# A change to a kernel

A Trainium2 kernel in Tile for eight cores. Each change is traced through the code before it is run; then its result is given, and at the end why.

## The inputs

From the reference program:

~~~python
D_MODEL = 1024
BATCH = 1
SEQ = 1024
DEPTH = 2
GRID_W = 64
EPS = 1e-6
ROPE_THETA = 10000.0
Q_BLOCK = 128
MLA_HEADS = 6
MLA_NOPE = 64
MLA_ROPE = 32
MLA_V = 64
MLA_QK = MLA_NOPE + MLA_ROPE
Q_LORA = 256
KV_LORA = 128
MLA_WIDTH = MLA_HEADS * MLA_V
NA_HEADS = 6
NA_DIM = 64
NA_WIDTH = NA_HEADS * NA_DIM
NA_KR_MAX = 8
NA_KC = 16
DIFF_HEADS = 4
DIFF_QK = 32
DIFF_V = 2 * DIFF_QK
DIFF_WIDTH = DIFF_HEADS * DIFF_V
MIX_WIDTH = MLA_WIDTH + NA_WIDTH + DIFF_WIDTH
IN_SIZES = (Q_LORA, KV_LORA, MLA_ROPE, 3 * NA_WIDTH, 3 * DIFF_WIDTH, MLA_WIDTH, NA_WIDTH, DIFF_WIDTH)
N_IN = sum(IN_SIZES)
IN_SPLITS = tuple(sum(IN_SIZES[:i + 1]) for i in range(len(IN_SIZES) - 1))
kernel_name = "hybrid_mla_natten_diff_encoder"
_drawn_inputs = setup_float32
def setup_float32(seed: int = 0) -> dict:
    key = jax.random.key(0)
    ks = jax.random.split(key, 24)
    f32 = jnp.float32
    L = DEPTH
    def nrm(k, shape, s):
        return jax.random.normal(k, shape, f32) * s
    def gain(k, shape):
        return 1.0 + 0.05 * jax.random.normal(k, shape, f32)
    return {
        "x": jax.random.normal(ks[0], (BATCH, SEQ, D_MODEL), f32),
        "c": jax.random.normal(ks[1], (BATCH, D_MODEL), f32),
        "ada_w": nrm(ks[2], (L, D_MODEL, 3 * D_MODEL), 0.5 * D_MODEL ** -0.5),
        "ada_b": nrm(ks[3], (L, 3 * D_MODEL), 0.02),
        "norm_g": gain(ks[4], (L, D_MODEL)),
        "w_in": nrm(ks[5], (L, D_MODEL, N_IN), D_MODEL ** -0.5),
        "q_lat_g": gain(ks[6], (L, Q_LORA)),
        "w_uq": nrm(ks[7], (L, Q_LORA, MLA_HEADS * MLA_QK), Q_LORA ** -0.5),
        "kv_lat_g": gain(ks[8], (L, KV_LORA)),
        "w_ukv": nrm(ks[9], (L, KV_LORA, MLA_HEADS * (MLA_NOPE + MLA_V)), KV_LORA ** -0.5),
        "mla_q_g": gain(ks[10], (L, MLA_QK)),
        "mla_k_g": gain(ks[11], (L, MLA_QK)),
        "na_q_g": gain(ks[12], (L, NA_DIM)),
        "na_k_g": gain(ks[13], (L, NA_DIM)),
        "na_rpb": nrm(ks[14], (L, NA_HEADS, 2 * NA_KR_MAX - 1, 2 * NA_KC - 1), 0.1),
        "diff_q_g": gain(ks[15], (L, DIFF_QK)),
        "diff_k_g": gain(ks[16], (L, DIFF_QK)),
        "lam_q1": nrm(ks[17], (L, DIFF_QK), 0.1),
        "lam_k1": nrm(ks[18], (L, DIFF_QK), 0.1),
        "lam_q2": nrm(ks[19], (L, DIFF_QK), 0.1),
        "lam_k2": nrm(ks[20], (L, DIFF_QK), 0.1),
        "subln_g": gain(ks[21], (L, DIFF_V)),
        "w_out": nrm(ks[22], (L, MIX_WIDTH, D_MODEL), MIX_WIDTH ** -0.5),
    }
def setup_float32(seed=0):
    import zlib
    import numpy as np
    out = dict(_drawn_inputs(seed))
    spreads = {}
    factors = {'ada_b': 4.734,
     'norm_g': 7.898,
     'q_lat_g': 8.0,
     'w_uq': 4.107,
     'kv_lat_g': 8.0,
     'mla_q_g': 8.0,
     'mla_k_g': 8.0,
     'na_q_g': 8.0,
     'na_k_g': 8.0,
     'na_rpb': 8.0,
     'diff_q_g': 8.0,
     'diff_k_g': 8.0,
     'lam_q1': 8.0,
     'lam_k1': 8.0,
     'lam_q2': 8.0,
     'lam_k2': 8.0,
     'subln_g': 8.0}
    for name, (base, spread) in spreads.items():
        noise = np.random.default_rng([zlib.crc32(name.encode()), seed]).standard_normal(out[name].shape)
        drawn = base * np.exp(spread * noise) if base else spread * noise
        out[name] = __import__('jax').numpy.asarray(drawn.astype(out[name].dtype))
    for name, factor in factors.items():
        out[name] = (out[name] * factor).astype(out[name].dtype)
    return out
def setup_inputs():
    return {k: jnp.asarray(v).astype(jnp.bfloat16) for k, v in setup_float32(0).items()}
~~~

## The kernel

This version passes the check below. Parts that the changes do not touch are left out, as marked.

~~~python
import math
import ml_dtypes
import numpy as np
import concourse.bass as bass
from concourse import mybir
from concourse.expressions import smax, smin
F32 = mybir.dt.float32
F16 = mybir.dt.float16
BF = mybir.dt.bfloat16
AF = mybir.ActivationFunctionType
ALU = mybir.AluOpType
AX = mybir.AxisListType
ET = mybir.EngineType
EPS = 1e-6
GROUP = [list(range(8))]
def input_shard_spec():
    a = ("core_a", "core_b", "hbm")
    return {"x": (None, a, None), "ada_w": (None, None, a), "ada_b": (None, a)}
def _mask_table():
    m = np.full((8, 128, 5, 128), -1e30, np.float32)
    p = np.arange(128)
    for c in range(8):
# ... lines 23 to 44 left out
    rope = np.concatenate([co, co, -si, si], axis=1).astype(np.float32)
# ... lines 46 to 52 left out
def kernel(tc, ins, outs):
    nc = tc.nc
    out = outs[0]
    V, A, G, PE, SP = nc.vector, nc.scalar, nc.gpsimd, nc.tensor, nc.sync
# ... lines 57 to 65 left out
    rp_d = [nc.dram_tensor(f"rpad{l}", [94, 127], BF) for l in range(2)]
    scr_d = nc.dram_tensor("scratch", [4, 8], F16)
    gn_d = nc.dram_tensor("gath_na", [8, 128, 1158], F16)
# ... lines 69 to 74 left out
    with st:
        cp = st.enter_context(tc.tile_pool(name="const", bufs=1))
        wk = st.enter_context(tc.tile_pool(name="work", bufs=1))
        gp = st.enter_context(tc.tile_pool(name="gath", bufs=1))
        ps = st.enter_context(tc.psum_pool(name="ps", bufs=1))
        st.enter_context(tc.manual_schedule(engines={ET.SP}))
        def pS(shape=(128, 512), dt=F32, name="pS"):
            return ps.tile(list(shape), dt, name=name, tag="s", bufs=3)
        def pT(shape=(128, 512), dt=F32, name="pT"):
            return ps.tile(list(shape), dt, name=name, tag="t", bufs=3)
        def small(shape, dt=F32, name="sm"):
            return ps.tile(list(shape), dt, name=name, tag="sm", bufs=2)
        def tl(shape, dt=F32, name="t", tag=None, bufs=1):
            return wk.tile(list(shape), dt, name=name, tag=tag or name, bufs=bufs)
        def bc(ap, shape):
            return ap.broadcast_to(list(shape))
        vrow = cp.tile([22, 128], BF, name="vrow")
        A.dma_start(vrow[0:8, :], ins["c"][0].rearrange("(k p) -> k p", p=128))
        identb = cp.tile([128, 128], BF, name="identb")
        SP.dma_start(identb[:], identb_d[:, :])
        A.dma_start(vrow[8:14, :], ins["ada_b"].rearrange("l (k p) -> (l k) p", p=128))
        x_tok = cp.tile([128, 1024], BF, name="x_tok")
        SP.dma_start(x_tok[:], ins["x"][0])
        A.dma_start(vrow[14:22, :], ins["norm_g"][0].rearrange("(k p) -> k p", p=128))
        def load_ada(l):
            t = tl([128, 8, 384], BF, name=f"ada{l}", tag="wD" if l == 0 else "bt")
            SP.dma_start(t[:], ins["ada_w"][l].rearrange("(k p) n -> p k n", p=128))
            return t
        ada = {0: load_ada(0)}
        sel = cp.tile([6, 384], F16, name="sel")
        SP.dma_start(sel[:], sel_d[:, :])
        ident16 = cp.tile([128, 128], F16, name="ident16")
        SP.dma_start(ident16[:], ident16_d[:, :])
        ident32 = cp.tile([128, 128], F32, name="ident32")
        SP.dma_start(ident32[:], ident_d[:, :])
        WG = {"A": (1824, 2336), "B": (0, 416), "C": (800, 1568), "D": (416, 800), "E": (1568, 1824), "F": (2336, 3360)}
        def load_w(l, g):
            a, b = WG[g]
            t = tl([128, 8, b - a], BF, name=f"w{g}{l}", tag=f"w{g}")
            src = ins["w_in"][l].rearrange("(k p) n -> p k n", p=128)[:, :, a:b]
            if b - a > 512:
                m = (b - a) // 2
                SP.dma_start(t[:, :, 0:m], src[:, :, 0:m])
                SP.dma_start(t[:, :, m:], src[:, :, m:])
            else:
                SP.dma_start(t[:], src)
            return t
        def load_wout(l):
            t = tl([128, 8, 1024], BF, name=f"wout{l}", tag="wF")
            src = ins["w_out"][l].rearrange("(k p) n -> p k n", p=128)
            SP.dma_start(t[:, 4:8], src[:, 4:8])
            SP.dma_start(t[:, 0:4], src[:, 0:4])
            return t
        def load_lat(l):
            ukv = tl([128, 768], BF, name=f"ukv{l}", tag="ukv")
            SP.dma_start(ukv[:], ins["w_ukv"][l])
            uq = tl([128, 2, 576], BF, name=f"uq{l}", tag="uq")
            SP.dma_start(uq[:], ins["w_uq"][l].rearrange("(k p) n -> p k n", p=128))
            return uq, ukv
        grow = tl([1, 2, 576], BF, name="grow", tag="r", bufs=2)
        go = {"mla_q_g": 0, "mla_k_g": 96, "na_q_g": 192, "na_k_g": 256, "diff_q_g": 320, "diff_k_g": 352, "subln_g": 384,
              "lam_q1": 448, "lam_k1": 480, "lam_q2": 512, "lam_k2": 544}
        rope = cp.tile([128, 64], F32, name="rope")
        G.dma_start(rope[:], rope_d[bass.ds(pid * 128, 128), :])
        for nm in ("diff_k_g", "mla_k_g", "diff_q_g", "mla_q_g", "na_k_g", "na_q_g"):
            n = ins[nm].shape[-1]
            G.dma_start(grow[0:1, :, go[nm]:go[nm] + n], ins[nm].rearrange("(a l) n -> a l n", a=1))
        W = {0: {}, 1: {}}
        ng = {}
        W[0]["A"] = load_w(0, "A")
        onesb = cp.tile([1, 128], BF, name="onesb")
        V.memset(onesb[:], 1.0)
        eps = cp.tile([128, 1], F32, name="eps")
# ... lines 148 to 150 left out
        vec = cp.tile([128, 22], F32, name="vec")
        V.tensor_copy(vec[:], pv_[:])
        sc = cp.tile([128, 8], F32, name="sc")
        sc2 = cp.tile([128, 8, 2], F16, name="sc2")
        A.activation(sc[:], vec[:, 0:8], AF.Exp, scale=-1.0)
        V.tensor_scalar(sc[:], sc[:], 1e30, 1.0, ALU.min, ALU.add)
        V.reciprocal(sc[:], sc[:])
        V.tensor_tensor(sc[:], sc[:], vec[:, 0:8], ALU.mult)
        V.tensor_copy(sc2[:, :, 0], sc[:])
        V.tensor_tensor(sc2[:, :, 1], sc[:], sc2[:, :, 0], ALU.subtract)
        modg = {}
        def mod_exchange(l):
            modg[l] = tl([6, 8, 128], F16, name=f"modg{l}", tag="modg")
            pm = small([128, 3, 2], name="pmod")
            for q in range(3):
                for k in range(8):
                    PE.matmul(pm[:, q, :], ada[l][:, k, q * 128:(q + 1) * 128], sc2[:, k, :], start=(k == 0), stop=(k == 7))
            mc = tl([128, 3], name="mc")
            V.tensor_tensor(mc[:], pm[:, :, 0], vec[:, 8 + 3 * l:11 + 3 * l], ALU.add)
            V.tensor_tensor(mc[:], mc[:], pm[:, :, 1], ALU.add)
            m2 = tl([128, 3, 2], F16, name="m2")
            V.tensor_copy(m2[:, :, 0], mc[:])
            V.tensor_tensor(m2[:, :, 1], mc[:], m2[:, :, 0], ALU.subtract)
            pmt = small([6, 128], F16, name="pmodT")
            PE.transpose(pmt[:], m2[:].rearrange("p q t -> p (q t)"), ident16[:])
            modr = tl([6, 128], F16, name="modr")
            V.tensor_copy(modr[:], pmt[:])
            with tc.collective(replica_groups=GROUP, shared_outs=[modg[l][:]], sems=1) as c_:
                inc = c_.remote_dma_broadcast_einops(modg[l][:], modr[:], remote_sem=c_.sems[0], repeat="R p f -> S p R f")
                c_.wait_inc(c_.sems[0], inc, acquire=[modg[l][:]])
        def mod_bc(dst, l, which, half):
            for i in range(4):
                r_, q = divmod(8 * which + 4 * half + i, 3)
                PE.matmul(dst[:, i * 128:(i + 1) * 128], sel[:, q * 128:(q + 1) * 128], modg[l][:, r_, :], start=True, stop=True)
        def rstd(ss, name, bias=None, newton=False):
            n = ss.shape[-1]
            r = tl([128, n], name=name, tag="rs", bufs=6)
            A.activation(r[:], ss, AF.Ln, bias=eps[:] if bias is None else bias)
            A.activation(r[:], r[:], AF.Exp, scale=-0.5)
            if newton:
                m = tl([128, n], name=name + "m", tag="rsm", bufs=4)
                a = tl([128, n], name=name + "a", tag="rsa", bufs=4)
                G.tensor_scalar(m[:], ss, EPS if bias is None else bias, 0.5, ALU.add, ALU.mult)
                G.tensor_tensor(a[:], r[:], r[:], ALU.mult)
                G.tensor_tensor(a[:], a[:], m[:], ALU.mult)
                G.tensor_scalar(a[:], a[:], -1.0, 1.5, ALU.mult, ALU.add)
                G.tensor_tensor(r[:], r[:], a[:], ALU.mult)
            return r
        def w4(name):
            return tl([128, 1024], name=name, tag="w4", bufs=2)
        mod_exchange(0)
        SP.dma_start(scr_d[0:1, 0:1], modg[0][0:1, 0, 0:1])
        junk = tl([128, 1024], BF, name="junk", tag="hlT")
        xss = tl([128, 1], name="xss")
        A.activation(junk[:], x_tok[:], AF.Square, scale=1.0 / 32, accum_out=xss[:])
        xr = rstd(xss[:], "xr", newton=True)
        xn = w4("xn")
        xnT = tl([128, 1024], name="xnT", tag="x1")
        for a in range(2):
            s_ = slice(a * 512, (a + 1) * 512)
            V.tensor_scalar(xn[:, s_], x_tok[:, s_], xr[:], None, ALU.mult)
            pt = pS(name="pxT")
            for k in range(4):
                c0 = a * 512 + k * 128
                PE.transpose(pt[:, k * 128:(k + 1) * 128], xn[:, c0:c0 + 128], ident32[:])
            (A.copy if a else V.tensor_copy)(xnT[:, s_], pt[:])
        W[0]["E"] = load_w(0, "E")
        rt_ = {}
        for l in range(2):
            rt_[l] = cp.tile([94, 31], BF, name=f"rpt{l}")
            V.memset(rt_[l][:], 0.0)
            SP.dma_start(rt_[l][2:92, :], ins["na_rpb"][l].rearrange("h d u -> (h d) u"))
        W[0]["B"] = load_w(0, "B")
        latg = cp.tile([128, 2, 384], BF, name="latg")
        def load_latg(l):
            SP.dma_start(latg[:, l, 256:384], ins["kv_lat_g"][l:l + 1, :].broadcast_to([128, 128]))
            SP.dma_start(latg[:, l, 0:256], ins["q_lat_g"][l:l + 1, :].broadcast_to([128, 256]))
        load_latg(0)
        W[0]["uq"], W[0]["ukv"] = load_lat(0)
        W[0]["C"] = load_w(0, "C")
        W[0]["D"] = load_w(0, "D")
        ada[1] = load_ada(1)
        mask = cp.tile([128, 640], BF, name="mask")
        G.dma_start(mask[:], mask_d[bass.ds(pid, 1), :, :].rearrange("a p n -> (a p) n"))
        for nm in ("subln_g", "lam_q1", "lam_k1", "lam_q2", "lam_k2"):
            n = ins[nm].shape[-1]
            G.dma_start(grow[0:1, :, go[nm]:go[nm] + n], ins[nm].rearrange("(a l) n -> a l n", a=1))
        flip = cp.tile([128, 128], BF, name="flip")
        SP.dma_start(flip[:], flip_d[:, :])
        seln = cp.tile([128, 768], F16, name="seln")
        SP.dma_start(seln[:], seln_d[:, :])
        mt = cp.tile([128, 8, 98], F16, name="mt")
        G.memset(mt[:], 0.0)
        mTn = [cp.tile([128, 128], F16, name=f"mTn{i}") for i in range(2)]
        for t in mTn:
            G.memset(t[:], 0.0)
        gb, RT, neglam, lam_init = [], [], [], []
        for l in range(2):
            g_ = cp.tile([128, 576], BF, name=f"gb{l}")
            for a, b in ((0, 512), (512, 576)):
                pg = pT(name="pg")
                PE.matmul(pg[:, 0:b - a], onesb[:], grow[0:1, l, a:b], start=True, stop=True)
                A.copy(g_[:, a:b], pg[:, 0:b - a])
            gb.append(g_)
            rt = {}
            for nm, o in (("dk", 352), ("dq", 320), ("mk", 160), ("mq", 64)):
                c_ = cp.tile([128, 64], F32, name=f"rt_{nm}{l}")
                G.tensor_tensor(c_[:, 0:32], g_[:, o:o + 32], rope[:, 0:32], ALU.mult)
                G.tensor_tensor(c_[:, 32:48], g_[:, o + 16:o + 32], rope[:, 32:48], ALU.mult)
                G.tensor_tensor(c_[:, 48:64], g_[:, o:o + 16], rope[:, 48:64], ALU.mult)
                rt[nm] = c_
            RT.append(rt)
            lv = cp.tile([128, 64], F32, name=f"lv{l}")
            ls = cp.tile([128, 2], F32, name=f"ls{l}")
            G.tensor_tensor(lv[:, 0:32], g_[:, 448:480], g_[:, 480:512], ALU.mult)
            G.tensor_tensor(lv[:, 32:64], g_[:, 512:544], g_[:, 544:576], ALU.mult)
            V.tensor_reduce(ls[:], lv[:].rearrange("p (a n) -> p a n", a=2), AX.X, ALU.add)
            A.activation(ls[:], ls[:], AF.Exp)
            nl = cp.tile([128, 1], F32, name=f"nl{l}")
            li = 0.8 - 0.6 * math.exp(-0.3 * l)
            V.tensor_tensor(nl[:], ls[:, 1:2], ls[:, 0:1], ALU.subtract)
            V.tensor_scalar(nl[:], nl[:], -li, None, ALU.add)
            neglam.append(nl)
            lam_init.append(li)
        gd = gp.tile([128, 8, 1284], F16, name="gd")
        gm = gp.tile([128, 8, 1926], F16, name="gm")
        sd = gp.tile([128, 1284], F16, name="sd")
        sm_ = gp.tile([128, 1926], F16, name="sm_")
        sn = gp.tile([128, 1158], F16, name="sn")
# ... lines 280 to 283 left out
        G.memset(sm_[96:128, 0:1536], 64.0)
        for v_ in (sd_v, sm_v, sn_v):
            G.memset(v_[:, :, 64:65], 1.0)
        for l in range(2):
            rp_ = tl([94, 127], BF, name=f"rpp{l}")
            V.memset(rp_[:], 0.0)
            V.tensor_scalar(rp_[:, 48:79], rt_[l][:, ::-1], 8.0, None, ALU.mult)
            SP.dma_start(rp_d[l][:, :], rp_[:])
        def bias_table(l):
            bt = tl([128, 5, 6, 128], BF, name=f"bt{l}", tag="bt")
            for j in range(5):
                for kr in range(2):
                    for qr in range(2):
                        base = rp_d[l][bass.ds(dr0 + (2 * j + kr - qr), 1), :]
                        src = bass.AP(base.tensor, base.offset, [[1, 64], [15 * 127, 6], [1, 64]])
                        SP.dma_start(bt[kr * 64:(kr + 1) * 64, j, :, qr * 64:(qr + 1) * 64], src)
            for j in range(5):
                G.tensor_tensor(bt[:, j, :, :], bt[:, j, :, :],
                                bc(mask[:, j * 128:(j + 1) * 128].unsqueeze(1), [128, 6, 128]), ALU.add)
            return bt
        BT = {}
        def hT_pair(l):
            hhT = tl([128, 1024], F16, name=f"hhT{l}", tag="hhT")
            hlT = tl([128, 1024], F16, name=f"hlT{l}", tag="hlT") if l == 0 else None
            return hhT, hlT
        pmc = small([128, 24], name="pmc")
        for r_ in range(8):
            PE.matmul(pmc[:, 3 * r_:3 * r_ + 3], modg[0][:, r_, :], sel[:, ::128], start=True, stop=True)
        A0 = tl([128, 8], name="A0")
        B0 = tl([128, 8], name="B0")
        V.scalar_tensor_tensor(A0[:], pmc[:, 8:16], 1.0, vec[:, 14:22], ALU.add, ALU.mult)
        V.tensor_copy(B0[:], pmc[:, 0:8])
        hT0 = hT_pair(0)
        h32 = w4("h32")
        for k in range(8):
            c_ = slice(k * 128, (k + 1) * 128)
            (G if k % 4 == 3 else V).tensor_scalar(h32[:, c_], xnT[:, c_], A0[:, k:k + 1], B0[:, k:k + 1], ALU.mult, ALU.add)
            A.activation(hT0[0][:, c_], xnT[:, c_], AF.Identity, bias=B0[:, k:k + 1], scale=A0[:, k:k + 1])
            if k % 4 == 3:
                s_ = slice((k - 3) * 128, (k + 1) * 128)
                V.tensor_tensor(hT0[1][:, s_], h32[:, s_], hT0[0][:, s_], ALU.subtract)
        def layer(l, hT):
            w = W[l]
            two = l == 0
            hh, hl = hT
            g_ = gb[l]
            def proj(dst, wt, a, b, lo):
                lo = lo if two else 0
                for k in range(8):
                    PE.matmul(dst, hh[:, k * 128:(k + 1) * 128], wt[:, k, a:b], start=(k == 0), stop=(k == 7 and not lo))
                if lo:
                    for k in range(8):
                        PE.matmul(dst[:, 0:lo], hl[:, k * 128:(k + 1) * 128], wt[:, k, a:a + lo], start=False, stop=(k == 7))
            def sums(srcs, H, d, n, name):
                sq = tl([128, H, d], name="sq" + name, tag="sq")
                o = 0
                for s_ in srcs:
                    k = s_.shape[1]
                    A.activation(sq[:, o:o + k], s_, AF.Square, scale=n ** -0.5)
                    o += k
                ss = tl([128, H], name="ss" + name, tag="ss", bufs=4)
                V.tensor_reduce(ss[:], sq[:], AX.X, ALU.add)
                return ss
            def rope_raw(dst, src, tab, H, name, eng=V):
                u = tl([128, H, 32], name="ru" + name, tag="ru", bufs=2)
                v4 = src.rearrange("p h (a e) -> p h a e", a=2)
                eng.tensor_tensor(u[:].rearrange("p h (a e) -> p h a e", a=2), v4[:, :, ::-1, :],
                                bc(tab[:, 32:64].rearrange("p (a e) -> p a e", a=2).unsqueeze(1), [128, H, 2, 16]), ALU.mult)
                eng.tensor_tensor(dst, src, bc(tab[:, 0:32].unsqueeze(1), [128, H, 32]), ALU.mult)
                eng.tensor_tensor(dst, dst, u[:], ALU.add)
            def scaled(r, rs, H, d, hi, lo, eng):
                rb = bc(rs[:].unsqueeze(2), [128, H, d])
                if not two:
                    eng.tensor_tensor(hi, r, rb, ALU.mult)
                    return
                t = tl([128, H, d], name="tsc", tag="tsc", bufs=2)
                eng.tensor_tensor(t[:], r, rb, ALU.mult)
                A.copy(hi, t[:])
                eng.tensor_tensor(lo, t[:], hi, ALU.subtract)
            def transposes(dst, src_of, n, rows, eng):
                pt = small([128, 1024], F16, name="ptr")
                for i in range(n):
                    PE.transpose(pt[0:rows, i * 128:(i + 1) * 128], src_of(i), ident16[:])
                eng(dst, pt[0:rows, 0:n * 128])
# ... lines 368 to 371 left out
            kd = pa[:, 0:256].rearrange("p (u d) -> p u d", d=32)
            ss = sums([kd], 8, 32, 32, "dk")
            r = tl([128, 8, 32], name="rdk", tag="r", bufs=2)
            rope_raw(r[:], kd, RT[l]["dk"], 8, "dk")
            rs = rstd(ss[:], "rsdk", newton=two)
            pav = pT(name="pdv")
            proj(pav[:, 0:256], w["A"], 256, 512, 0)
            A.copy(sd_v[:, :, 0:64], pav[:, 0:256].rearrange("p (h e) -> p h e", e=64))
            if two:
                kst = tl([128, 8, 96], F16, name="kst", tag="hx", bufs=3)
                scaled(r[:], rs, 8, 32, kst[:, :, 0:32], kst[:, :, 32:64], V)
                G.tensor_copy(kst[:, :, 64:96], kst[:, :, 0:32])
                transposes(sd[0:96, 0:1024], lambda i: kst[:, i, :], 8, 96, V.tensor_copy)
# ... lines 385 to 397 left out
            qd = pq[:, 0:256].rearrange("p (u d) -> p u d", d=32)
            ss = sums([qd], 8, 32, 32, "dq")
            qc = tl([128, 8, 32], name="qc", tag="qc")
            A.copy(qc[:], qd)
            r = tl([128, 8, 32], name="rdq", tag="r", bufs=2)
            rope_raw(r[:], qc[:], RT[l]["dq"], 8, "dq", G)
            rs = rstd(ss[:], "rsdq", newton=two)
            qst = tl([128, 8, 96], F16, name="qst", tag="hx", bufs=3)
            if two:
                scaled(r[:], rs, 8, 32, qst[:, :, 0:32], qst[:, :, 64:96], G)
                G.tensor_copy(qst[:, :, 32:64], qst[:, :, 0:32])
            else:
# ... lines 410 to 414 left out
            transposes(qdT[0:96].rearrange("p u t -> p (u t)"), lambda i: qst[:, i, :], 8, 96, A.copy)
            pb = pT(name="plat")
            proj(pb[:, 0:416], w["B"], 0, 416, 416)
            sql = tl([128, 416], name="sql", tag="sq")
            ssl = tl([128, 3], name="ssl", bufs=2)
            A.activation(sql[:, 0:256], pb[:, 0:256], AF.Square, scale=1.0 / 16, accum_out=ssl[:, 0:1])
            A.activation(sql[:, 256:384], pb[:, 256:384], AF.Square, scale=128 ** -0.5, accum_out=ssl[:, 1:2])
            A.activation(sql[:, 384:416], pb[:, 384:416], AF.Square, scale=96 ** -0.5, accum_out=ssl[:, 2:3])
            rl_ = rstd(ssl[:, 0:2], "rslat", newton=two)
            lat = tl([128, 384], F32 if two else F16, name=f"lat{l}", tag="tsc", bufs=2)
            for i, (a, b) in enumerate(((256, 384), (0, 256))):
                V.scalar_tensor_tensor(lat[:, a:b], pb[:, a:b], rl_[:, 1 - i:2 - i], latg[:, l, a:b], ALU.mult, ALU.mult)
            kr = tl([128, 1, 32], name="kr")
            rope_raw(kr[:], pb[:, 384:416].rearrange("p (h e) -> p h e", h=1), RT[l]["mk"], 1, "mk")
            kb = tl([128, 1], name="kb")
            V.tensor_scalar(kb[:], ssl[:, 2:3], EPS, None, ALU.add)
            if two:
                lat2 = tl([128, 2, 384], F16, name="lat2", tag="hx", bufs=3)
# ... lines 433 to 445 left out
            kv = [p_[:, 0:384].rearrange("p (h e) -> p h e", e=128) for p_ in pk]
            ss = sums([v_[:, :, 0:64] for v_ in kv], 6, 64, 96, "mk")
            r = tl([128, 6, 96], name="rmk", tag="r", bufs=2)
            for i in range(2):
                h3 = slice(3 * i, 3 * i + 3)
                V.tensor_tensor(r[:, h3, 0:64], kv[i][:, :, 0:64], bc(g_[:, 96:160].unsqueeze(1), [128, 3, 64]), ALU.mult)
                A.copy(sm_v[:, h3, 0:64], kv[i][:, :, 64:128])
            G.tensor_copy(r[:, :, 64:96], bc(kr[:], [128, 6, 32]))
            rs = rstd(ss[:], "rsmk", bias=kb[:], newton=two)
            kh = tl([128, 6, 96], F16, name="kh", tag="hx", bufs=3)
            kl = tl([128, 6, 96], F16, name="kl", tag="hx2", bufs=2) if two else None
            scaled(r[:], rs, 6, 96, kh[:], kl[:] if two else None, V)
            if two:
                transposes(sm_[0:96, 0:768], lambda i: kh[:, i, :], 6, 96, A.copy)
                transposes(sm_[0:96, 768:1536], lambda i: kl[:, i, :], 6, 96, V.tensor_copy)
                cc.remote_dma_broadcast_einops(gm[:], sm_[:], remote_sem=cc.sems[1], repeat="R p f -> S p R f")
            else:
                transposes(sm_[0:96, 768:1536], lambda i: kh[:, i, :], 6, 96, V.tensor_copy)
# ... lines 464 to 467 left out
            proj(pnv[:, 0:384], w["C"], 384, 768, 0)
            A.copy(sn_v[:, :, 0:64], pnv[:, 0:384].rearrange("p (h e) -> p h e", e=64))
            def na_head(p_, o, name, hi, lo, eng):
                src = p_[:, 0:384].rearrange("p (h e) -> p h e", e=64)
                ss = sums([src], 6, 64, 64, name)
                r = tl([128, 6, 64], name="r" + name, tag="r", bufs=2)
                V.tensor_tensor(r[:], src, bc(g_[:, o:o + 64].unsqueeze(1), [128, 6, 64]), ALU.mult)
                rs = rstd(ss[:], "rs" + name, newton=two)
                scaled(r[:], rs, 6, 64, hi, lo, eng)
            nk = tl([128, 6, 128], F16, name="nk", tag="hx", bufs=3)
            na_head(pn, 256, "nk", nk[:, :, 0:64], nk[:, :, 64:128], V)
            if two:
                transposes(sn[:, 0:768], lambda i: nk[:, i, :], 6, 128, A.copy)
            else:
                G.memset(sn[64:128, 0:768], 64.0)
                transposes(sn[0:64, 0:768], lambda i: nk[:, i, 0:64], 6, 64, A.copy)
            cc.remote_dma_broadcast_einops(gn_d[:, :, :], sn[:], remote_sem=cc.sems[2], repeat="R p f -> S R p f")
            cc.wait_inc(cc.sems[0], 16, acquire=[gd[:]])
            cc.wait_inc(cc.sems[1], 16, acquire=[gm[:]])
            cc.wait_inc(cc.sems[2], 16, acquire=[gn_d[:, :, :]])
            coll.__exit__(None, None, None)
            if two:
                BT[0] = bias_table(0)
                W[0]["F"] = load_w(0, "F")
            kna = tl([128, 5, 1158], F16, name=f"kna{l}", tag="wC")
            SP.dma_start(kna[:], gn_d[bass.ds(p0, 5), :, :].rearrange("j p f -> p j f"))
            pu = [pS(name="pu0"), pT(name="pu1")]
            for i in range(2):
                n = 0
                for o in ((0, 384) if two else (0,)):
# ... lines 498 to 504 left out
            for i in range(2):
                A.copy(qc[:, 3 * i:3 * i + 3], qm[i])
            r = tl([128, 6, 96], name="rmq", tag="r", bufs=2)
            G.tensor_tensor(r[:, :, 0:64], qc[:, :, 0:64], bc(g_[:, 0:64].unsqueeze(1), [128, 6, 64]), ALU.mult)
            rope_raw(r[:, :, 64:96], qc[:, :, 64:96], RT[l]["mq"], 6, "mq", G)
            rs = rstd(ss[:], "rsmq", newton=two)
            qh = tl([128, 6, 96], F16, name="qh", tag="hx", bufs=3)
            ql = tl([128, 6, 96], F16, name="ql", tag="hx2", bufs=2) if two else None
            scaled(r[:], rs, 6, 96, qh[:], ql[:] if two else None, G)
            qhT = tl([128, 6, 128], F16, name="qhT", tag="qhT")
            transposes(qhT[0:96].rearrange("p u t -> p (u t)"), lambda i: qh[:, i, :], 6, 96, A.copy)
            if two:
                qlT = tl([128, 6, 128], F16, name="qlT", tag="qlT")
# ... lines 518 to 530 left out
            else:
                G.memset(q1[:, :, 64:96], 0.0)
                na_head(pnq, 192, "nq", q1[:, :, 0:64], None, V)
                transposes(q1T[0:96].rearrange("p u t -> p (u t)"), lambda i: q1[:, i, 0:96], 6, 96, A.copy)
            gs, gt = w4("gs"), w4("gt")
            sg = tl([128, 1024], F16, name="sg")
            for a in range(2):
                s_ = slice(a * 512, (a + 1) * 512)
                pg = (pS, pT)[a](name="pgate")
                proj(pg[:], w["F"], a * 512, (a + 1) * 512, 0)
                A.copy(gs[:, s_], pg[:])
                G.tensor_scalar(gs[:, s_], gs[:, s_], -60.0, 0.0, ALU.max, ALU.add)
                A.activation(gt[:, s_], gs[:, s_], AF.Exp, scale=-1.0)
                A.activation(gt[:, s_], gt[:, s_], AF.Ln, bias=1.0)
                A.activation(gt[:, s_], gt[:, s_], AF.Exp, scale=-1.0)
            G.tensor_tensor(sg[:, 0:768], gt[:, 0:768], gs[:, 0:768], ALU.mult)
            G.tensor_scalar(gs[:, 768:1024], gs[:, 768:1024], 1.0 - lam_init[l], 0.0, ALU.mult, ALU.add)
            for h in range(4):
                c_ = slice(768 + 64 * h, 832 + 64 * h)
                G.tensor_tensor(gs[:, c_], gs[:, c_], g_[:, 384:448], ALU.mult)
            G.tensor_tensor(sg[:, 768:1024], gt[:, 768:1024], gs[:, 768:1024], ALU.mult)
            wo = load_wout(l)
            if two:
                load_latg(1)
                ng[1] = tl([128, 1024], BF, name="ng1", tag="ng")
                SP.dma_start(ng[1][:], ins["norm_g"][1:2, :].broadcast_to([128, 1024]))
                for g in "AB":
                    W[1][g] = load_w(1, g)
                W[1]["uq"], W[1]["ukv"] = load_lat(1)
                W[1]["E"] = load_w(1, "E")
            gbc = tl([128, 1024], name="gbc")
            for a in range(2):
                p_ = pT(name="pgb")
                mod_bc(p_, l, 2, a)
                A.copy(gbc[:, a * 512:(a + 1) * 512], p_[:])
            AB = None
            if two:
                W[1]["D"] = load_w(1, "D")
                mod_exchange(1)
                AB = w4("A2"), w4("B2")
                for a in range(2):
                    s_ = slice(a * 512, (a + 1) * 512)
                    psc, psh = pT(name="psc"), pT(name="psh")
                    mod_bc(psc, 1, 1, a)
                    mod_bc(psh, 1, 0, a)
                    V.scalar_tensor_tensor(AB[0][:, s_], psc[:], 1.0, ng[1][:, s_], ALU.add, ALU.mult)
                    A.copy(AB[1][:, s_], psh[:])
            ocat = tl([128, 1024], F16, name="ocat", tag="hk")
            oT = tl([128, 1024], F16, name="oT", tag="hlT")
            bt = BT[l]
            mxs = {}
            def S(kind, u):
                if kind not in mxs:
                    mxs[kind] = tl([128, 8, 2], name="mx" + kind, tag="mx", bufs=3)
                mx = mxs[kind]
# ... lines 586 to 629 left out
            def P_of(pt_, n, scale):
                P = tl([128, 512], F16, name="P", tag="P", bufs=4)
                A.activation(P[:, 0:n], pt_[:, 0:n], AF.Exp, scale=scale)
                return P
            def ST(kind, u, pv):
                if kind == "n":
                    for j0, j1 in ((0, 3), (3, 5)):
# ... lines 637 to 649 left out
                        P = P_of(s_, n, 0.125)
# ... lines 651 to 653 left out
                for a in range(2):
# ... lines 655 to 669 left out
                    P = P_of(s_, 512, (32 if kind == "d" else 96) ** -0.5)
                    for i in range(4):
                        j = a * 4 + i
                        v_ = gd[:, j, 1024 + (u // 2) * 65:1089 + (u // 2) * 65] if kind == "d" else gm[:, j, 1536 + u * 65:1601 + u * 65]
                        PE.matmul(pv, P[:, i * 128:(i + 1) * 128], v_, start=(j == 0), stop=(j == 7))
            def out_T(k0, n, eng):
                pt = small([128, 512], F16, name="pto")
                for i in range(n):
                    PE.transpose(pt[:, i * 128:(i + 1) * 128], ocat[:, (k0 + i) * 128:(k0 + i + 1) * 128], ident16[:])
                eng(oT[:, k0 * 128:(k0 + n) * 128], pt[:, 0:n * 128])
            def fin_d(pv, hp):
                rl = tl([128, 4], name="rl", bufs=2)
                V.reciprocal(rl[:], pv[:, :, 64])
                rn = tl([128, 2], name="rn", bufs=2)
                V.tensor_scalar(rn[:], rl[:, 1::2], neglam[l][:], None, ALU.mult)
                o1 = tl([128, 2, 64], name="o1", bufs=2)
                o2 = tl([128, 2, 64], name="o2", bufs=2)
                V.tensor_tensor(o1[:], pv[:, 0::2, 0:64], bc(rl[:, 0::2].unsqueeze(2), [128, 2, 64]), ALU.mult)
                V.tensor_tensor(o2[:], pv[:, 1::2, 0:64], bc(rn[:].unsqueeze(2), [128, 2, 64]), ALU.mult)
                G.tensor_tensor(o1[:], o1[:], o2[:], ALU.add)
                sso = tl([128, 2], name="sso", bufs=2)
                for i in range(2):
                    A.activation(o2[:, i], o1[:, i], AF.Square, scale=0.125, accum_out=sso[:, i:i + 1])
                rs = rstd(sso[:], "rsod")
                for i in range(2):
                    c_ = slice(768 + (2 * hp + i) * 64, 832 + (2 * hp + i) * 64)
                    V.scalar_tensor_tensor(ocat[:, c_], o1[:, i], rs[:, i:i + 1], sg[:, c_], ALU.mult, ALU.mult)
                out_T(6 + hp, 1, A.copy)
            def fin_h(pv, u, o):
                rl = tl([128, 1], name="rlh", bufs=3)
                V.reciprocal(rl[:], pv[:, 64:65])
                c_ = slice(o + u * 64, o + u * 64 + 64)
                V.scalar_tensor_tensor(ocat[:, c_], pv[:, 0:64], rl[:], sg[:, c_], ALU.mult, ALU.mult)
            groups = [("d", 0, 4), ("d", 4, 4), ("m", 0, 3), ("m", 3, 3), ("n", 0, 3), ("n", 3, 3)]
            def stage1(i):
                kind, u0, n = groups[i]
                for u in range(u0, u0 + n):
                    S(kind, u)
                mrows(kind, u0, n, 4 * (i % 2))
            def stage2(i):
                kind, u0, n = groups[i]
                pv = small([128, n, 65], name="pv" + kind)
                for u in range(u0, u0 + n):
                    ST(kind, u, pv[:, u - u0, :])
                    if kind != "d":
                        fin_h(pv[:, u - u0, :], u, 384 if kind == "n" else 0)
                if kind == "d":
                    fin_d(pv, u0 // 4)
            stage1(0)
            for i in range(1, 6):
                stage1(i)
                stage2(i - 1)
            out_T(0, 3, A.copy)
            stage2(5)
            out_T(3, 3, V.tensor_copy)
            if two:
                W[1]["C"] = load_w(1, "C")
                BT[1] = bias_table(1)
            py = [pS(name="py0"), pS(name="py1")]
# ... lines 729 to 734 left out
        py, gbc, (A2, B2) = layer(0, hT0)
# ... lines 736 to 758 left out
        py, gbc, _ = layer(1, hT1)
# ... lines 760 to 766 left out
        with tc.collective(replica_groups=GROUP, shared_outs=[gm[:]], sems=1) as c_:
            inc = c_.remote_dma_broadcast_einops(fin, xo[:], remote_sem=c_.sems[0], repeat="R p f -> S p R f")
            c_.wait_inc(c_.sems[0], inc, acquire=[gm[:]])
        SP.dma_start(out[0].rearrange("(r p) f -> p r f", r=8), fin)
~~~

## The check

Each version is built for the chip and then run in the instruction-level simulator with its race detector on. The run must end, and the outputs must be finite and agree with the reference within bounds. A version can fail by a data race, a semaphore race, a deadlock, NaN or inf, wrong values, a read of memory that it has not written, or a refusal by the build. The simulator fills memory that was never written with NaN and refuses most reads of bytes that still belong to an earlier tile. Tile gives a tile its slot at its first write; tiles of one tag take their slots in the order in which the code first writes them, while other ready work may be reordered; a deadlock over slots is found when the kernel is built. The race detector takes semaphore waits and drains, with what follows from them, as order. Queue order serves between TensorE's matmuls and transposes, except in the row-tile case below; on another engine it does not order a compute instruction's write after an earlier compute instruction's read, whatever the distance. It also counts as data races, when nothing orders them, two engines on one PSUM bank and 32-partition quadrant, reads included; two matmuls from different row tiles of one tiling mode into one bank and quadrant; and two Pool instructions in which different Q7 cores both read or both write the same 16 partitions, the cores being counted from each operand's start partition. A wait on an engine's compute instruction covers its earlier compute instructions. Most reads of SBUF or PSUM bytes last written under another tensor's name are refused, padding included.

## Change 1, to the kernel above

~~~diff
--- before.py
+++ after.py
@@ -97,7 +97,7 @@
         SP.dma_start(x_tok[:], ins["x"][0])
         A.dma_start(vrow[14:22, :], ins["norm_g"][0].rearrange("(k p) -> k p", p=128))
         def load_ada(l):
-            t = tl([128, 8, 384], BF, name=f"ada{l}", tag="wD" if l == 0 else "bt")
+            t = tl([128, 8, 384], BF, name=f"ada{l}", tag="wD" if l == 0 else "wA")
             SP.dma_start(t[:], ins["ada_w"][l].rearrange("(k p) n -> p k n", p=128))
             return t
         ada = {0: load_ada(0)}
@@ -159,8 +159,7 @@
         V.tensor_copy(sc2[:, :, 0], sc[:])
         V.tensor_tensor(sc2[:, :, 1], sc[:], sc2[:, :, 0], ALU.subtract)
         modg = {}
-        def mod_exchange(l):
-            modg[l] = tl([6, 8, 128], F16, name=f"modg{l}", tag="modg")
+        def mod_vec(l):
             pm = small([128, 3, 2], name="pmod")
             for q in range(3):
                 for k in range(8):
@@ -175,6 +174,9 @@
             PE.transpose(pmt[:], m2[:].rearrange("p q t -> p (q t)"), ident16[:])
             modr = tl([6, 128], F16, name="modr")
             V.tensor_copy(modr[:], pmt[:])
+            return modr
+        def mod_send(l, modr):
+            modg[l] = tl([6, 8, 128], F16, name=f"modg{l}", tag="modg")
             with tc.collective(replica_groups=GROUP, shared_outs=[modg[l][:]], sems=1) as c_:
                 inc = c_.remote_dma_broadcast_einops(modg[l][:], modr[:], remote_sem=c_.sems[0], repeat="R p f -> S p R f")
                 c_.wait_inc(c_.sems[0], inc, acquire=[modg[l][:]])
@@ -182,28 +184,20 @@
             for i in range(4):
                 r_, q = divmod(8 * which + 4 * half + i, 3)
                 PE.matmul(dst[:, i * 128:(i + 1) * 128], sel[:, q * 128:(q + 1) * 128], modg[l][:, r_, :], start=True, stop=True)
-        def rstd(ss, name, bias=None, newton=False):
+        def rstd(ss, name, bias=None):
             n = ss.shape[-1]
             r = tl([128, n], name=name, tag="rs", bufs=6)
             A.activation(r[:], ss, AF.Ln, bias=eps[:] if bias is None else bias)
             A.activation(r[:], r[:], AF.Exp, scale=-0.5)
-            if newton:
-                m = tl([128, n], name=name + "m", tag="rsm", bufs=4)
-                a = tl([128, n], name=name + "a", tag="rsa", bufs=4)
-                G.tensor_scalar(m[:], ss, EPS if bias is None else bias, 0.5, ALU.add, ALU.mult)
-                G.tensor_tensor(a[:], r[:], r[:], ALU.mult)
-                G.tensor_tensor(a[:], a[:], m[:], ALU.mult)
-                G.tensor_scalar(a[:], a[:], -1.0, 1.5, ALU.mult, ALU.add)
-                G.tensor_tensor(r[:], r[:], a[:], ALU.mult)
             return r
         def w4(name):
             return tl([128, 1024], name=name, tag="w4", bufs=2)
-        mod_exchange(0)
+        mod_send(0, mod_vec(0))
         SP.dma_start(scr_d[0:1, 0:1], modg[0][0:1, 0, 0:1])
         junk = tl([128, 1024], BF, name="junk", tag="hlT")
         xss = tl([128, 1], name="xss")
         A.activation(junk[:], x_tok[:], AF.Square, scale=1.0 / 32, accum_out=xss[:])
-        xr = rstd(xss[:], "xr", newton=True)
+        xr = rstd(xss[:], "xr")
         xn = w4("xn")
         xnT = tl([128, 1024], name="xnT", tag="x1")
         for a in range(2):
@@ -214,6 +208,41 @@
                 c0 = a * 512 + k * 128
                 PE.transpose(pt[:, k * 128:(k + 1) * 128], xn[:, c0:c0 + 128], ident32[:])
             (A.copy if a else V.tensor_copy)(xnT[:, s_], pt[:])
+        gb, RT, neglam = {}, {}, {}
+        lam_init = [0.8 - 0.6 * math.exp(-0.3 * l) for l in range(2)]
+        def gains(l):
+            g_ = cp.tile([128, 576], BF, name=f"gb{l}")
+            for a, b in ((0, 448), (448, 576)):
+                pg = small([128, 512], name="pg")
+                PE.matmul(pg[:, 0:b - a], onesb[:], grow[0:1, l, a:b], start=True, stop=True)
+                (V.tensor_copy if l == 0 else A.copy)(g_[:, a:b], pg[:, 0:b - a])
+            gb[l] = g_
+            RT[l] = {}
+        def table(l, nm, eng):
+            o = {"dk": 352, "dq": 320, "mk": 160, "mq": 64}[nm]
+            g_ = gb[l]
+            c_ = cp.tile([128, 64], F32, name=f"rt_{nm}{l}")
+            eng.tensor_tensor(c_[:, 0:32], g_[:, o:o + 32], rope[:, 0:32], ALU.mult)
+            eng.tensor_tensor(c_[:, 32:48], g_[:, o + 16:o + 32], rope[:, 32:48], ALU.mult)
+            eng.tensor_tensor(c_[:, 48:64], g_[:, o:o + 16], rope[:, 48:64], ALU.mult)
+            RT[l][nm] = c_
+        def lam(l):
+            g_ = gb[l]
+            lv = cp.tile([128, 64], F32, name=f"lv{l}")
+            ls = cp.tile([128, 2], F32, name=f"ls{l}")
+            G.tensor_tensor(lv[:, 0:32], g_[:, 448:480], g_[:, 480:512], ALU.mult)
+            G.tensor_tensor(lv[:, 32:64], g_[:, 512:544], g_[:, 544:576], ALU.mult)
+            V.tensor_reduce(ls[:], lv[:].rearrange("p (a n) -> p a n", a=2), AX.X, ALU.add)
+            A.activation(ls[:], ls[:], AF.Exp)
+            nl = cp.tile([128, 1], F32, name=f"nl{l}")
+            V.tensor_tensor(nl[:], ls[:, 1:2], ls[:, 0:1], ALU.subtract)
+            V.tensor_scalar(nl[:], nl[:], -lam_init[l], None, ALU.add)
+            neglam[l] = nl
+        gains(0)
+        table(0, "dk", V)
+        table(0, "mk", G)
+        table(0, "dq", G)
+        table(0, "mq", G)
         W[0]["E"] = load_w(0, "E")
         rt_ = {}
         for l in range(2):
@@ -229,7 +258,7 @@
         W[0]["uq"], W[0]["ukv"] = load_lat(0)
         W[0]["C"] = load_w(0, "C")
         W[0]["D"] = load_w(0, "D")
-        ada[1] = load_ada(1)
+        W[0]["F"] = load_w(0, "F")
         mask = cp.tile([128, 640], BF, name="mask")
         G.dma_start(mask[:], mask_d[bass.ds(pid, 1), :, :].rearrange("a p n -> (a p) n"))
         for nm in ("subln_g", "lam_q1", "lam_k1", "lam_q2", "lam_k2"):
@@ -244,34 +273,6 @@
         mTn = [cp.tile([128, 128], F16, name=f"mTn{i}") for i in range(2)]
         for t in mTn:
             G.memset(t[:], 0.0)
-        gb, RT, neglam, lam_init = [], [], [], []
-        for l in range(2):
-            g_ = cp.tile([128, 576], BF, name=f"gb{l}")
-            for a, b in ((0, 512), (512, 576)):
-                pg = pT(name="pg")
-                PE.matmul(pg[:, 0:b - a], onesb[:], grow[0:1, l, a:b], start=True, stop=True)
-                A.copy(g_[:, a:b], pg[:, 0:b - a])
-            gb.append(g_)
-            rt = {}
-            for nm, o in (("dk", 352), ("dq", 320), ("mk", 160), ("mq", 64)):
-                c_ = cp.tile([128, 64], F32, name=f"rt_{nm}{l}")
-                G.tensor_tensor(c_[:, 0:32], g_[:, o:o + 32], rope[:, 0:32], ALU.mult)
-                G.tensor_tensor(c_[:, 32:48], g_[:, o + 16:o + 32], rope[:, 32:48], ALU.mult)
-                G.tensor_tensor(c_[:, 48:64], g_[:, o:o + 16], rope[:, 48:64], ALU.mult)
-                rt[nm] = c_
-            RT.append(rt)
-            lv = cp.tile([128, 64], F32, name=f"lv{l}")
-            ls = cp.tile([128, 2], F32, name=f"ls{l}")
-            G.tensor_tensor(lv[:, 0:32], g_[:, 448:480], g_[:, 480:512], ALU.mult)
-            G.tensor_tensor(lv[:, 32:64], g_[:, 512:544], g_[:, 544:576], ALU.mult)
-            V.tensor_reduce(ls[:], lv[:].rearrange("p (a n) -> p a n", a=2), AX.X, ALU.add)
-            A.activation(ls[:], ls[:], AF.Exp)
-            nl = cp.tile([128, 1], F32, name=f"nl{l}")
-            li = 0.8 - 0.6 * math.exp(-0.3 * l)
-            V.tensor_tensor(nl[:], ls[:, 1:2], ls[:, 0:1], ALU.subtract)
-            V.tensor_scalar(nl[:], nl[:], -li, None, ALU.add)
-            neglam.append(nl)
-            lam_init.append(li)
         gd = gp.tile([128, 8, 1284], F16, name="gd")
         gm = gp.tile([128, 8, 1926], F16, name="gm")
         sd = gp.tile([128, 1284], F16, name="sd")
@@ -284,10 +285,10 @@
         G.memset(sm_[96:128, 0:1536], 64.0)
         for v_ in (sd_v, sm_v, sn_v):
             G.memset(v_[:, :, 64:65], 1.0)
-        for l in range(2):
+        def bias_rows(l):
             rp_ = tl([94, 127], BF, name=f"rpp{l}")
-            V.memset(rp_[:], 0.0)
-            V.tensor_scalar(rp_[:, 48:79], rt_[l][:, ::-1], 8.0, None, ALU.mult)
+            G.memset(rp_[:], 0.0)
+            G.tensor_scalar(rp_[:, 48:79], rt_[l][:, ::-1], 8.0, 0.0, ALU.mult, ALU.add)
             SP.dma_start(rp_d[l][:, :], rp_[:])
         def bias_table(l):
             bt = tl([128, 5, 6, 128], BF, name=f"bt{l}", tag="bt")
@@ -315,13 +316,15 @@
         V.tensor_copy(B0[:], pmc[:, 0:8])
         hT0 = hT_pair(0)
         h32 = w4("h32")
-        for k in range(8):
-            c_ = slice(k * 128, (k + 1) * 128)
-            (G if k % 4 == 3 else V).tensor_scalar(h32[:, c_], xnT[:, c_], A0[:, k:k + 1], B0[:, k:k + 1], ALU.mult, ALU.add)
-            A.activation(hT0[0][:, c_], xnT[:, c_], AF.Identity, bias=B0[:, k:k + 1], scale=A0[:, k:k + 1])
-            if k % 4 == 3:
-                s_ = slice((k - 3) * 128, (k + 1) * 128)
-                V.tensor_tensor(hT0[1][:, s_], h32[:, s_], hT0[0][:, s_], ALU.subtract)
+        for a in range(2):
+            for k in range(4 * a, 4 * a + 4):
+                c_ = slice(k * 128, (k + 1) * 128)
+                V.tensor_scalar(h32[:, c_], xnT[:, c_], A0[:, k:k + 1], B0[:, k:k + 1], ALU.mult, ALU.add)
+                if k % 2:
+                    c2 = slice((k - 1) * 128, (k + 1) * 128)
+                    A.copy(hT0[0][:, c2], h32[:, c2])
+            s_ = slice(a * 512, (a + 1) * 512)
+            (G if a else V).tensor_tensor(hT0[1][:, s_], h32[:, s_], hT0[0][:, s_], ALU.subtract)
         def layer(l, hT):
             w = W[l]
             two = l == 0
@@ -373,7 +376,7 @@
             ss = sums([kd], 8, 32, 32, "dk")
             r = tl([128, 8, 32], name="rdk", tag="r", bufs=2)
             rope_raw(r[:], kd, RT[l]["dk"], 8, "dk")
-            rs = rstd(ss[:], "rsdk", newton=two)
+            rs = rstd(ss[:], "rsdk")
             pav = pT(name="pdv")
             proj(pav[:, 0:256], w["A"], 256, 512, 0)
             A.copy(sd_v[:, :, 0:64], pav[:, 0:256].rearrange("p (h e) -> p h e", e=64))
@@ -401,7 +404,7 @@
             A.copy(qc[:], qd)
             r = tl([128, 8, 32], name="rdq", tag="r", bufs=2)
             rope_raw(r[:], qc[:], RT[l]["dq"], 8, "dq", G)
-            rs = rstd(ss[:], "rsdq", newton=two)
+            rs = rstd(ss[:], "rsdq")
             qst = tl([128, 8, 96], F16, name="qst", tag="hx", bufs=3)
             if two:
                 scaled(r[:], rs, 8, 32, qst[:, :, 0:32], qst[:, :, 64:96], G)
@@ -420,7 +423,7 @@
             A.activation(sql[:, 0:256], pb[:, 0:256], AF.Square, scale=1.0 / 16, accum_out=ssl[:, 0:1])
             A.activation(sql[:, 256:384], pb[:, 256:384], AF.Square, scale=128 ** -0.5, accum_out=ssl[:, 1:2])
             A.activation(sql[:, 384:416], pb[:, 384:416], AF.Square, scale=96 ** -0.5, accum_out=ssl[:, 2:3])
-            rl_ = rstd(ssl[:, 0:2], "rslat", newton=two)
+            rl_ = rstd(ssl[:, 0:2], "rslat")
             lat = tl([128, 384], F32 if two else F16, name=f"lat{l}", tag="tsc", bufs=2)
             for i, (a, b) in enumerate(((256, 384), (0, 256))):
                 V.scalar_tensor_tensor(lat[:, a:b], pb[:, a:b], rl_[:, 1 - i:2 - i], latg[:, l, a:b], ALU.mult, ALU.mult)
@@ -451,7 +454,7 @@
                 V.tensor_tensor(r[:, h3, 0:64], kv[i][:, :, 0:64], bc(g_[:, 96:160].unsqueeze(1), [128, 3, 64]), ALU.mult)
                 A.copy(sm_v[:, h3, 0:64], kv[i][:, :, 64:128])
             G.tensor_copy(r[:, :, 64:96], bc(kr[:], [128, 6, 32]))
-            rs = rstd(ss[:], "rsmk", bias=kb[:], newton=two)
+            rs = rstd(ss[:], "rsmk", bias=kb[:])
             kh = tl([128, 6, 96], F16, name="kh", tag="hx", bufs=3)
             kl = tl([128, 6, 96], F16, name="kl", tag="hx2", bufs=2) if two else None
             scaled(r[:], rs, 6, 96, kh[:], kl[:] if two else None, V)
@@ -472,7 +475,7 @@
                 ss = sums([src], 6, 64, 64, name)
                 r = tl([128, 6, 64], name="r" + name, tag="r", bufs=2)
                 V.tensor_tensor(r[:], src, bc(g_[:, o:o + 64].unsqueeze(1), [128, 6, 64]), ALU.mult)
-                rs = rstd(ss[:], "rs" + name, newton=two)
+                rs = rstd(ss[:], "rs" + name)
                 scaled(r[:], rs, 6, 64, hi, lo, eng)
             nk = tl([128, 6, 128], F16, name="nk", tag="hx", bufs=3)
             na_head(pn, 256, "nk", nk[:, :, 0:64], nk[:, :, 64:128], V)
@@ -487,10 +490,18 @@
             cc.wait_inc(cc.sems[2], 16, acquire=[gn_d[:, :, :]])
             coll.__exit__(None, None, None)
             if two:
+                SP.dma_start(scr_d[1:2, 0:1], gm[0:1, 7, 0:1])
+                ada[1] = load_ada(1)
+                for i in range(2):
+                    bias_rows(i)
                 BT[0] = bias_table(0)
-                W[0]["F"] = load_w(0, "F")
             kna = tl([128, 5, 1158], F16, name=f"kna{l}", tag="wC")
             SP.dma_start(kna[:], gn_d[bass.ds(p0, 5), :, :].rearrange("j p f -> p j f"))
+            gbc = tl([128, 1024], name="gbc")
+            for a in range(2):
+                p_ = pT(name="pgb")
+                mod_bc(p_, l, 2, a)
+                A.copy(gbc[:, a * 512:(a + 1) * 512], p_[:])
             pu = [pS(name="pu0"), pT(name="pu1")]
             for i in range(2):
                 n = 0
@@ -507,7 +518,7 @@
             r = tl([128, 6, 96], name="rmq", tag="r", bufs=2)
             G.tensor_tensor(r[:, :, 0:64], qc[:, :, 0:64], bc(g_[:, 0:64].unsqueeze(1), [128, 6, 64]), ALU.mult)
             rope_raw(r[:, :, 64:96], qc[:, :, 64:96], RT[l]["mq"], 6, "mq", G)
-            rs = rstd(ss[:], "rsmq", newton=two)
+            rs = rstd(ss[:], "rsmq")
             qh = tl([128, 6, 96], F16, name="qh", tag="hx", bufs=3)
             ql = tl([128, 6, 96], F16, name="ql", tag="hx2", bufs=2) if two else None
             scaled(r[:], rs, 6, 96, qh[:], ql[:] if two else None, G)
@@ -558,15 +569,12 @@
                     W[1][g] = load_w(1, g)
                 W[1]["uq"], W[1]["ukv"] = load_lat(1)
                 W[1]["E"] = load_w(1, "E")
-            gbc = tl([128, 1024], name="gbc")
-            for a in range(2):
-                p_ = pT(name="pgb")
-                mod_bc(p_, l, 2, a)
-                A.copy(gbc[:, a * 512:(a + 1) * 512], p_[:])
-            AB = None
             if two:
                 W[1]["D"] = load_w(1, "D")
-                mod_exchange(1)
+            def next_mod():
+                if not two:
+                    return None
+                mod_send(1, mod_vec(1))
                 AB = w4("A2"), w4("B2")
                 for a in range(2):
                     s_ = slice(a * 512, (a + 1) * 512)
@@ -575,6 +583,14 @@
                     mod_bc(psh, 1, 0, a)
                     V.scalar_tensor_tensor(AB[0][:, s_], psc[:], 1.0, ng[1][:, s_], ALU.add, ALU.mult)
                     A.copy(AB[1][:, s_], psh[:])
+                return AB
+            if two:
+                for nm in ("dk", "dq", "mk", "mq"):
+                    if nm == "dk":
+                        gains(1)
+                    table(1, nm, G)
+                lam(0)
+                lam(1)
             ocat = tl([128, 1024], F16, name="ocat", tag="hk")
             oT = tl([128, 1024], F16, name="oT", tag="hlT")
             bt = BT[l]
@@ -717,6 +733,8 @@
                     fin_d(pv, u0 // 4)
             stage1(0)
             for i in range(1, 6):
+                if i == 2:
+                    AB = next_mod()
                 stage1(i)
                 stage2(i - 1)
             out_T(0, 3, A.copy)
~~~

### Trace

**Step 1. The hunks in order.**
- `load_ada`: `ada1` moves from tag `bt` to tag `wA`.
- `mod_exchange` splits into `mod_vec` (PSUM tag `sm`, tiles `mc`, `m2`, `modr`) and `mod_send` (tile `modg`, one semaphore).
- `rstd` loses its Newton step, hence tags `rsm` and `rsa`; the printed call sites lose `newton`.
- New `gains`, `table` and `lam`. `gains(0)` and four tables run just after `xnT`. `pg` moves from tag `t` to `sm`, split at 448.
- `load_ada(1)` leaves the preamble, and `load_w(0, "F")` takes its place.
- The old loop over `gb`, `RT` and `neglam` goes.
- `bias_rows` moves to G and after the collective.
- `h32` is all on V, `hT0[0]` is a copy of it, and the second subtract is on G.
- After the collective: a scratch DMA, `load_ada(1)`, `bias_rows`, `BT[0]`; `gbc` moves forward.
- `next_mod` runs at `i == 2`; `gains(1)`, the layer 1 tables and both `lam` calls run after the layer 0 gates.

**Step 2. `ada1` on tag `wA`.** The order of first writes is `wA0`, `ada1`, `wA1`, with one slot. `wA0` is read by `proj(..., w["A"], ...)` before the collective's exit. `wA1` is issued by `for g in "AB"`, yet `ada[1]` is read later, in `mod_vec(1)` at `i == 2`. Can SP, held in order, stall for ever on `wA1`? It needs the 24 `pm` matmuls. These need `ada1`, `sc2` and an `sm` slot, so `stage2(0)` must get through. That stage needs `gd`, `sg` and `neglam[0]`; `w["F"]`, `wout` and `ng[1]` are all issued on SP before `wA1`. No printed instruction in stages 0 and 1 needs an SP DMA after `wA1`. `mrows` is left out, so its body is not used here. No cycle appears. Sizes are 8·384·2 = 6144 bytes against 8·512·2 = 8192, within the slot.

**Step 3. `mod_vec` and `mod_send`.** `modg[1]` takes the single `modg` slot at the second exchange. The last printed readers of `modg[0]` are the `mod_bc(p_, l, 2, a)` matmuls, now before the gates. `modr` comes back as a tile and is sent in the same call. `psc` and `psh` wait on the exchange, which waits on no later `t` tile. `AB` is bound in `layer` on trip `i == 2` in both layers (None in layer 1), so it is defined at the end.

**Step 4. `rstd` without Newton.** All printed calls match the new signature. The Ln/Exp pair remains, with `eps` or `kb` as the bias. The error grows somewhat. The Trainium skill's page on activation LUTs gives 165 ULP as the measured maximum for `exp`, about 2e-5 relative. Nothing here makes a value non-finite.

**Step 5. `gains(0)` in its new place.** The inner lines are

`for a, b in ((0, 448), (448, 576)):`
`PE.matmul(pg[:, 0:b - a], onesb[:], grow[0:1, l, a:b], start=True, stop=True)`

The first trip reads `grow[0:1, 0, 0:448]`, the second `grow[0:1, 0, 448:576]`. Who has written those columns by then? The early loop lists `diff_k_g`, `mla_k_g`, `diff_q_g`, `mla_q_g`, `na_k_g`, `na_q_g`. With `go` and the lengths these are 352–384, 96–192, 320–352, 0–96, 256–320 and 192–256. Together they cover 0–384 exactly.

Columns 384–448 are `subln_g`, and 448–576 are the four `lam_*` vectors. Their loop, `for nm in ("subln_g", "lam_q1", "lam_k1", "lam_q2", "lam_k2")`, stands after `mask`, unchanged. Before the change the gains loop came after it, following `mTn`. Now `gains(0)` comes before `W[0]["E"]`, `rt_`, `latg`, `W[0]["F"]` and `mask`, thus before that loop.

**Step 6. Could scheduling put the late DMAs first?** Dependencies come from the access history in code order. At the matmul, the bytes 384–447 of row `l = 0` have no earlier write, so the matmul waits on none. The later DMA into them becomes a write after that read, and is ordered behind it. So the order is fixed the wrong way round on every schedule.

Do the bytes hold anything valid? `grow` is the printed first tile of tag `r`, and no memset of it is printed between its `tl` call and `gains(0)`; lines 148 to 150 are left out and precede `vec`, but the surrounding visible uses concern the vector row. The source DMAs for these columns are the ones that come later. The first matmul therefore takes 64 never-written columns, and the second takes 128 of 128.

**Step 7. What those columns would do.** A never-written element is NaN in the simulator, and 1.0 times it would go to `pg`, then to `gb[0][:, 384:576]`. `gb[0][:, 384:448]` multiplies the gates, and 448–576 gives `neglam[0]`. So the bad data is not idle padding. `gains(1)` runs after both loops and is sound.

**Step 8. Longer life of `grow`.** It holds one of the two `r` slots until `gains(1)`. Layer 0's `rdk`, `rdq`, `rmk`, `rnk`, `rmq` and `rnq` must then share the other. Each is finished by its own `scaled` without needing a later `r` tile, so with slots from a free pool they go in turn. This costs time but closes no cycle.

**Step 9. The remaining edits.** `pg` is [128, 512] in fp32, 2048 bytes, one bank; 448 columns fit. V copies it to bf16 SBUF, which is legal. `table` on G reads SBUF only: `g_` columns 0–384 and `rope`, both written before. `bias_rows` on G reads `rt_`, filled by V and SP earlier, and `rp_d` is written before `bias_table` reads it, both on SP under Tile's dependencies. The scratch DMA reads `gm[0:1, 7, 0:1]` after `acquire=[gm[:]]` and writes row 1 of a [4, 8] tensor in the same dtype. `h32` halves are complete before each subtract: on the first trip k = 1 and 3 copy columns 0–512, on the second k = 5 and 7 copy 512–1024. The G subtract touches no PSUM.

**Step 10. Weighing.** The slot questions of steps 2 and 8 close. Step 5 does not: the first `pg` matmul reads `grow` columns 384–447 before the only printed DMA that fills them, in code order and so on every schedule. The read of unwritten memory is met first, early in the run; NaN in `neglam[0]` and the outputs would be its consequence. The forecast is a failure by a read of never-written memory, with NaN on the way as the nearest other description.

Verdict before the run: it reads memory that it has not written, or goes out of bounds (chance of passing: 3 in 100).

### Result

The version read memory that it had not written, or went out of bounds.

~~~text
concourse.bass_interp.WorkerFailure: Worker process crashed during simulation: 1 (exit code 1), 2 (exit code 1), 3 (exit code 1), 4 (exit code 1), 5 (exit code 1), 6 (exit code 1), 8 (exit code 1)
Worker 1 raised RuntimeError: Attempt to read data for sbuf tensor grow_132 (id: 13) accessed memory that's partially uninitialized
(The other workers' errors are in this exception's `raised`, and on stderr.)
~~~

## Trying a fix

Step 5 already found this. The message's `grow_132` is the tile `grow`: `gains(0)` reads its columns 384–447 in the first matmul and 448–575 in the second, before the loop over `subln_g` and `lam_*` fills them. This repair puts those five DMAs ahead of `gains(0)` in code order.

~~~diff
--- before.py
+++ after.py
@@ -239,4 +239,7 @@
             V.tensor_scalar(nl[:], nl[:], -lam_init[l], None, ALU.add)
             neglam[l] = nl
+        for nm in ("subln_g", "lam_q1", "lam_k1", "lam_q2", "lam_k2"):
+            n = ins[nm].shape[-1]
+            G.dma_start(grow[0:1, :, go[nm]:go[nm] + n], ins[nm].rearrange("(a l) n -> a l n", a=1))
         gains(0)
         table(0, "dk", V)
@@ -262,7 +265,4 @@
         mask = cp.tile([128, 640], BF, name="mask")
         G.dma_start(mask[:], mask_d[bass.ds(pid, 1), :, :].rearrange("a p n -> (a p) n"))
-        for nm in ("subln_g", "lam_q1", "lam_k1", "lam_q2", "lam_k2"):
-            n = ins[nm].shape[-1]
-            G.dma_start(grow[0:1, :, go[nm]:go[nm] + n], ins[nm].rearrange("(a l) n -> a l n", a=1))
         flip = cp.tile([128, 128], BF, name="flip")
         SP.dma_start(flip[:], flip_d[:, :])
~~~

The eleven vectors now cover columns 0 to 575 of both rows before either `pg` matmul, and Tile makes each matmul wait for its DMAs. No tile, slot or byte is added. The remaining risk is what the early stop hid: rounding without the Newton step under gains scaled by 8, or a race or wait in the moved `mod_send` and `ada1` around left-out lines. No printed line shows such a fault. Chance of passing: 83 in 100.

The patched version passed the check.

The two runs together bear the cause out: with the five DMAs after `gains(0)` in code order the read is refused, and with them before it the version passes. It was not run on a chip. The patch cures the fault and keeps the early `gains(0)` and its tables. No run tested another hunk alone.

## Why change 1 failed

The rule: of the writes of a tile, a read waits only on those that stand before it in code order, and most reads of its bytes with no such write are refused. The first half is how Tile takes its dependencies, from the accesses in code order; the second is what the check refuses and the message reports. Before the change, the gains loop stood after both loops over the gain vectors.

A chip would be harmed too (not run): the matmul would take stale SBUF bytes into the gates and `neglam[0]`, for no wait orders the DMAs before it.

The trace in hindsight. Steps 5 and 6 decided it: the column count 0–384 and the code order of the two loops; both recount correctly. Step 9's "`g_` columns 0–384 and `rope`, both written before" holds in code order, since each column of `pg` depends only on the same column of `grow`; the failing run merely stopped before that could be seen. In step 6, "the surrounding visible uses concern the vector row" was a guess about the left-out lines 148 to 150; the message shows that part of what was read of `grow` had not been written. The same step's "the bytes 384–447" are columns: in bf16 they are bytes 768–895 of that row. The finding does not change.

The error came from the simulation, so the build had gone through; since a deadlock over slots is found at the build, this agrees with steps 2 and 8 that the slots of tags `wA` and `r` close no cycle. The patched version differs from the failing one only in the place of one loop. Its pass shows that the other hunks, taken together, hold in this check: no second fault was hidden, and the outputs stay within bounds without the Newton step, which step 4 left as an error that "grows somewhat".

To carry over. When a consumer of a tile filled by several DMAs is moved earlier, list which columns each DMA fills and check that every one read is written before the new place in code order.
